# A change to a kernel

A Trainium2 kernel in raw Bass. Each change is traced through the code before it is run; then its result is given, and at the end why.

## The inputs

From the reference program:

~~~python
D_MODEL = 1024
BATCH = 1
SEQ = 256
DEPTH = 2
N_ATTN = (DEPTH + 1) // 2
N_LRU = DEPTH // 2
N_DENSE = (DEPTH + 1) // 2
N_MOE = DEPTH // 2
N_HEADS = 8
HEAD_DIM = D_MODEL // N_HEADS // 2
V_DIM = 2 * HEAD_DIM
Q_BLOCK = 128
SCALE = HEAD_DIM ** -0.5
NEG_INF = -1e30
NUM_BUCKETS = 32
MAX_EXACT = NUM_BUCKETS // 2
MAX_DISTANCE = 128
D_RNN = 1280
N_LRU_BLOCKS = 10
LRU_BLOCK = D_RNN // N_LRU_BLOCKS
CONV_WIDTH = 4
LRU_C = 8.0
D_FF = 2816
N_EXPERTS = 8
TOP_K = 2
D_FF_EXPERT = 3584
NORM_EPS = 1e-6
SUBLN_EPS = 1e-5
kernel_name = "hybrid_diffattn_rglru_moe"
~~~

The reference program's inputs, by name, type and shape:

~~~text
x: float32 [1, 256, 1024]
norm_mix: float32 [2, 1024]
norm_ffn: float32 [2, 1024]
norm_final: float32 [1024]
rel_bias: float32 [32, 8]
attn_w_qkv: float32 [1, 1024, 3072]
attn_w_o: float32 [1, 1024, 1024]
attn_lambda_q1: float32 [1, 64]
attn_lambda_k1: float32 [1, 64]
attn_lambda_q2: float32 [1, 64]
attn_lambda_k2: float32 [1, 64]
attn_subln: float32 [1, 128]
lru_w_in: float32 [1, 1024, 2560]
lru_conv_w: float32 [1, 4, 1280]
lru_conv_b: float32 [1, 1280]
lru_gate_a_w: float32 [1, 10, 128, 128]
lru_gate_a_b: float32 [1, 1280]
lru_gate_x_w: float32 [1, 10, 128, 128]
lru_gate_x_b: float32 [1, 1280]
lru_lambda: float32 [1, 1280]
lru_w_out: float32 [1, 1280, 1024]
ffn_w_gate: float32 [1, 1024, 2816]
ffn_w_up: float32 [1, 1024, 2816]
ffn_w_down: float32 [1, 2816, 1024]
moe_router: float32 [1, 1024, 8]
moe_w_gate: float32 [1, 8, 1024, 3584]
moe_w_up: float32 [1, 8, 1024, 3584]
moe_w_down: float32 [1, 8, 3584, 1024]
~~~

## The kernel

This version passes the check below. Parts that the changes do not touch are left out, as marked.

~~~python
import math
from contextlib import ExitStack
import numpy as np
import concourse.bass as bass
from concourse import mybir
F32 = mybir.dt.float32
F32R = mybir.dt.float32r
BF16 = mybir.dt.bfloat16
I32 = mybir.dt.int32
ALU = mybir.AluOpType
ACT = mybir.ActivationFunctionType
AX_X = mybir.AxisListType.X
# ... lines 13 to 19 left out
def build_trunk(nc, x, norm_mix, norm_ffn, norm_final, rel_bias, w_qkv, w_o, lq1, lk1, lq2, lk2, subln,
                w_in, conv_w, conv_b, ga_w, ga_b, gx_w, gx_b, lam_p, w_out,
                f_gate, f_up, f_down, router, m_gate, m_up, m_down, out):
    _, S, D = x.shape
# ... lines 24 to 31 left out
    R = w_out.shape[1]
    RB = R // P
# ... lines 34 to 80 left out
    P_OUT = len(static)
# ... lines 82 to 128 left out
    with ExitStack() as ctx:
# ... lines 130 to 142 left out
        work = sb("work", [P, 10760])
# ... lines 144 to 244 left out
        squares = work[:, 0:2048].rearrange("p (b n) -> p b n", b=NB)
        y_rows = work[:, 9728:10752]
        x_ring = work[:, 2560:2560 + XR * PIECE].rearrange("p (k n) -> p k n", k=XR)
        def land(n):
            s = land_slot(n)
            return x_ring[:, s, :] if s < XR else w_ring[:, s - XR, :]
        sel16 = sb("sel16", [P, NB, E], BF16)
        ps = ctx.enter_context(nc.psum_tensor("ps", [P, 8, 512], F32))
        GB, UB, TB, D0 = 0, 2, 4, 6
        M0, M1 = 4, 5
        GATE_BANKS = (6, 7, 1, 0, 5)
        LG, POS = 2, 3
        X_BANKS = (2, 3, 4, 5)
        O_BANKS = (3, 6, 3, 4)
        L_BANKS = (1, 2, 3, 4)
        ROOTS = 5
        G_MIX1, G_FFN0, G_FFN1 = KC, 2 * KC, 3 * KC
        landed = [sem(f"landed{s}") for s in range(XR + WR)]
        hi_ready, lo_ready, piece_used = sem("hi_ready"), sem("lo_ready"), sem("piece_used")
        in_x, in_table = [sem(f"in_x{b}") for b in range(NB)], sem("in_table")
        in_small, in_gain, in_lru, in_rel, rel_out = (sem("in_small"), sem("in_gain"),
                                                            sem("in_lru"), sem("in_rel"), sem("rel_out"))
        consts, late_consts = sem("consts"), sem("late_consts")
        dve_link, act_link, pool_link = sem("dve_link"), sem("act_link"), sem("pool_link")
        x_ready, sq_ready, var_ready, root_ready, hn_ready = (sem("x_ready"), sem("sq_ready"), sem("var_ready"),
                                                              sem("root_ready"), sem("hn_ready"))
        xt_ps, xt_hi_ok, xt_lo_ok = sem("xt_ps"), sem("xt_hi_ok"), sem("xt_lo_ok")
        prm_ps, prm_ok, rel_row_ok = sem("prm_ps"), sem("prm_ok"), sem("rel_row_ok")
        in_rows, sub_ok, osq_ok = sem("in_rows"), sem("sub_ok"), sem("osq_ok")
        lam_dot, lam_exp, decay_exp, decay_in = sem("lam_dot"), sem("lam_exp"), sem("decay_exp"), sem("decay_in")
        q_out, k_out, v_out_a, v_out_d = sem("q_out"), sem("k_out"), sem("v_out_a"), sem("v_out_d")
        s_done, masked, exp_done, probs = sem("s_done"), sem("masked"), sem("exp_done"), sem("probs")
        t_done, aT_ok, o_done = sem("t_done"), sem("aT_ok"), sem("o_done")
        ovar, oroot, on_ready = sem("ovar"), sem("oroot"), sem("on_ready")
        fs, fa, ft, fh, fl = sem("f_silu"), sem("f_act"), sem("f_tr"), sem("f_hi"), sem("f_lo")
        xb_zero, gexp_in, gexp_ok = sem("xb_zero"), sem("gexp_in"), sem("gexp_ok")
        cur_ok = sem("cur_ok")
        xb_ok, xc_ok, ri_ps, ri_ok, ix_ok = sem("xb_ok"), sem("xc_ok"), sem("ri_ps"), sem("ri_ok"), sem("ix_ok")
        a_ok = sem("a_ok")
        t_ok, sqt_ok, gelu_ok, y_ok, yh_ok, yl_ok = (sem("t_ok"), sem("sqt_ok"), sem("gelu_ok"), sem("y_ok"),
                                                     sem("yh_ok"), sem("yl_ok"))
        xtf_a, xtf_d, log_ps, sel_ok, pos_ps, route_ok = (sem("xtf_a"), sem("xtf_d"), sem("log_ps"), sem("sel_ok"),
                                                          sem("pos_ps"), sem("route_ok"))
        dl_ok, de_ok, h_hi_ok, h_lo_ok = sem("dl_ok"), sem("de_ok"), sem("h_hi_ok"), sem("h_lo_ok")
        oh_ok, oht_ps, oht_ok = sem("oh_ok"), sem("oht_ps"), sem("oht_ok")
        gat_ps, gat_hi, gat_lo = sem("gat_ps"), sem("gat_hi"), sem("gat_lo")
        es_ok, ea_ok, et_ps, eh_ok, el_ok = sem("es_ok"), sem("ea_ok"), sem("et_ps"), sem("eh_ok"), sem("el_ok")
        ys_hi, ys_lo, sc_ps, sc_ok, out_done = sem("ys_hi"), sem("ys_lo"), sem("sc_ps"), sem("sc_ok"), sem("out_done")
        member_ok, slot_ps, slot_ok, ys_ok = sem("member_ok"), sem("slot_ps"), sem("slot_ok"), sem("ys_ok")
        slot_link, col_ok, y_done = sem("slot_link"), sem("col_ok"), sem("y_done")
        last_ok = sem("last_ok")
        rows_in_h, rows_in_x, x_back = sem("rows_in_h"), sem("rows_in_x"), sem("x_back")
        pool_go = sem("pool_go")
        xg_ok, out_ok = sem("xg_ok"), sem("out_ok")
        hn_b1 = sem("hn_b1")
        sroot_ps, sroot_ok = sem("sroot_ps"), sem("sroot_ok")
        root_ps, gate_raw, ixs_ok = sem("root_ps"), sem("gate_raw"), sem("ixs_ok")
        in_w0, w0_hi, w0_lo, rel_scaled = sem("in_w0"), sem("w0_hi"), sem("w0_lo"), sem("rel_scaled")
        in_g, g_ps, gcol_ok, rw_ok = sem("in_g"), sem("g_ps"), sem("gcol_ok"), sem("rw_ok")
        sum_ps, rstd_ok, hcol_lo = sem("sum_ps"), sem("rstd_ok"), sem("hcol_lo")
        INIT = 32
        block = ctx.enter_context(nc.Block())
        @block.sync
        def _(sp):
            for b in range(NB):
                sp.dma_start(xres[:, b, :], x[0, b * P:(b + 1) * P, :]).then_inc(in_x[b], 16)
            def load(n, src, uses=0):
                if n >= WR:
                    sp.wait_ge(lo_ready, uses * PASS + (n - land_back(n) + 1))
                dst = land(n)[:, 0:src.shape[1] * src.shape[2]]
                sp.dma_start(dst.rearrange("p (c n) -> p c n", c=src.shape[1]), src).then_inc(landed[land_slot(n)], 16)
            for part in range(2):
                sp.dma_start(land(0)[:, 1024 * part:1024 * part + 1024].rearrange("p (c n) -> p c n", c=4),
                             static[0][:, 4 * part:4 * part + 4, :]).then_inc(landed[land_slot(0)] if part else in_w0, 16)
            for n in range(1, WR):
                load(n, static[n])
            for n in range(WR, P_MOE):
                if n == P_IN - 3:
                    sp.wait_ge(on_ready, 4)
                    sp.dma_start(gain[:, :], norm_ffn[1:2, :].to_broadcast([P, D])).then_inc(in_gain, 16)
                    sp.dma_start(wga, ga_w[0].rearrange("n d e -> d n e")).then_inc(in_lru, 16)
                    sp.dma_start(wgx, gx_w[0].rearrange("n d e -> d n e")).then_inc(in_lru, 16)
                load(n, static[n])
            sp.wait_ge(y_ok, 3)
            with nc.sync.Fori(0, E) as p:
                for j, src in enumerate(expert_pieces(p)):
                    load(P_MOE + j, src, uses=p)
            sp.wait_ge(hn_ready, 3)
            sp.dma_start(gain[:, :], norm_final.rearrange("(a n) -> a n", a=1).to_broadcast([P, D])).then_inc(in_gain, 16)
            sp.wait_ge(route_ok, 1)
            total = nc.sync.value_load(passes.bitcast(I32), min_val=E, max_val=E + XP)
            with nc.sync.If(total > E):
                with nc.sync.Fori(E, total) as p:
                    e = nc.sync.value_load(small[0:1, bass.ds(p + (312 - E), 1)].bitcast(I32), min_val=0,
                                           max_val=E - 1)
                    for j, src in enumerate(expert_pieces(e)):
                        load(P_MOE + j, src, uses=p)
            sp.wait_ge(rows_in_x, total * 16 + (INIT - 16))
            sp.dma_start(xres[:, :, :], x_rows[0:S, :].rearrange("(b p) n -> p b n", p=P)).then_inc(x_back, 16)
            for half in range(2):
                o = slice(512 * half, 512 * half + 512)
                sp.wait_ge(hn_ready, 4 + half)
                sp.dma_start(out[0, P:S, o], hn[:, 1, o]).then_inc(out_done, 16)
            sp.wait_ge(out_done, 16 * 2 * NB)
        @block.gpsimd
        def _(pool):
            nc.gpsimd.memset(ident[:, :], 0.0).then_inc(pool_link, 1)
            nc.gpsimd.memset(tri[:, :], 0.0).then_inc(pool_link, 1)
            pool.wait_ge(pool_link, 2)
            nc.gpsimd.affine_select(out=ident[:, :], in_=ident[:, :], compare_op=ALU.not_equal, fill=1.0,
                                    base=0, pattern=[[-1, P]], channel_multiplier=1).then_inc(consts, 1)
            with nc.allow_non_contiguous_dma(reason="small parameters"):
                pool.dma_start(relT, rel_bias.rearrange("b h -> h b")).then_inc(in_table, 16)
                rows = [(conv_w[0, j].rearrange("(n p) -> n p", p=P), RB) for j in range(4)]
                rows += [(a[0].rearrange("(n p) -> n p", p=P), RB) for a in (conv_b, ga_b, gx_b, lam_p)]
                for k, (src, n) in enumerate(rows):
                    pool.dma_start(rows_in[k * RB:k * RB + n, :], src).then_inc(in_rows, 16)
                nc.gpsimd.memset(rel_row[:, 0:P - 1], NEG / SCALE)
                nc.gpsimd.memset(rel_row[:, 3 * P - 1:3 * P], 0.0)
                pool.wait_ge(in_table, 16)
                nc.gpsimd.tensor_scalar(relT, relT, 1.0 / SCALE, None, ALU.mult).then_inc(rel_scaled, 1)
                pool.wait_ge(rel_scaled, 1)
                buckets = [bucket_of(n, BUCKETS, BUCKETS // 2, 128) for n in range(S)]
                single = BUCKETS // 2
                nc.gpsimd.tensor_copy(rel_row[:, P - 1:P - 1 + single], relT[:, 0:single])
                for k in range(single, BUCKETS):
                    n0, n1 = P - 1 + buckets.index(k), P - 1 + S - buckets[::-1].index(k)
                    ins = nc.gpsimd.tensor_copy(rel_row[:, n0:n1], relT[:, k:k + 1].to_broadcast([HEADS, n1 - n0]))
                ins.then_inc(rel_row_ok, 1)
                pool.wait_ge(rel_row_ok, 1)
                pool.dma_start(rel_scratch, rel_row).then_inc(rel_out, 16)
                for k, a in enumerate((lq1, lk1, lq2, lk2)):
                    pool.dma_start(lamv[:, k, :], a[0:1, :].to_broadcast([P, HD])).then_inc(in_small, 16)
                pool.dma_start(rw[:, :, :], router[0].rearrange("(c p) e -> p c e", p=P)).then_inc(in_small, 16)
            pool.wait_ge(rel_out, 16)
            skew = bass.AP(rel_scratch.tensor, 0, [[1, P], [3 * P, HEADS], [1, S]])
            pool.dma_start(bias, skew).then_inc(in_rel, 16)
            nc.gpsimd.affine_select(out=tri[:, :], in_=tri[:, :], compare_op=ALU.is_ge, fill=1.0,
                                    base=0, pattern=[[-1, P]], channel_multiplier=1).then_inc(late_consts, 1)
            nc.gpsimd.memset(ones[:, :], 1.0).then_inc(late_consts, 1)
            nc.gpsimd.iota(iota_s[:, :], pattern=[[1, P]], base=0, channel_multiplier=0,
                           allow_small_or_imprecise_dtypes=True).then_inc(late_consts, 1)
            nc.gpsimd.iota(iota_e, pattern=[[1, E]], base=0, channel_multiplier=0,
                           allow_small_or_imprecise_dtypes=True).then_inc(late_consts, 1)
            for b in range(NB):
                nc.gpsimd.iota(member[:, b, 0:1], pattern=[[1, 1]], base=1 + P * b, channel_multiplier=1,
                               allow_small_or_imprecise_dtypes=True).then_inc(late_consts, 1)
            nc.gpsimd.iota(spare_row, pattern=[[1, 1]], base=1 + S, channel_multiplier=1,
                           allow_small_or_imprecise_dtypes=True).then_inc(late_consts, 1)
            for j in range(RB // 2):
                pool.wait_ge(ri_ok, 2 * j + 2)
                nc.gpsimd.tensor_tensor(ix[:, 2 * j:2 * j + 2, :], ig, xc[:, j % 2], ALU.mult).then_inc(ix_ok, 1)
            pool.wait_ge(ix_ok, RB // 2)
            pool.wait_ge(sqt_ok, 2)
            nc.gpsimd.tensor_tensor(ix[:, RB // 2:RB, :], ix[:, RB // 2:RB, :], hs[:, RB // 2:RB, :],
                                    ALU.mult).then_inc(ixs_ok, 1)
            pool.wait_ge(in_gain, 16)
            for k, (b, o) in enumerate(H_PARTS):
                pool.wait_ge(x_ready, 10 + k)
                nc.gpsimd.tensor_tensor(hn[:, b, o], xres[:, b, o], gain[:, o], ALU.mult).then_inc(xg_ok, 1)
            pool.dma_start(x_rows[0:S, :].rearrange("(b p) n -> p b n", p=P), xres[:, :, :]).then_inc(rows_in_x, 16)
            pool.dma_start(x_rows[S:S + P, :], xres[:, 0, :]).then_inc(rows_in_x, 16)
            pool.wait_ge(hn_ready, 3)
            pool.dma_start(h_rows[0:S, :].rearrange("(b p) n -> p b n", p=P), hn[:, :, :]).then_inc(rows_in_h, 16)
            pool.dma_start(h_rows[S:S + P, :], hn[:, 0, :]).then_inc(rows_in_h, 16)
            def fetch(p):
                pool.wait_ge(slot_ok, p + 2)
# ... lines 412 to 438 left out
        def _(act):
# ... lines 440 to 443 left out
            def hi_upto(n):
                while done[0] <= n:
                    k = done[0]
                    act.wait_ge(landed[land_slot(k)], 16 * landings(k))
                    if k >= half_back(k):
                        act.wait_ge(piece_used, k - half_back(k) + 1)
                    copy(w_hi[:, half_slot(k), :], land(k)).then_inc(hi_ready, 1)
                    done[0] += 1
# ... lines 452 to 524 left out
            hi_upto(3)
            q_evac(0, 0)
            hi_upto(5)
            q_evac(2, 1)
            hi_upto(6)
# ... lines 530 to 532 left out
            hi_upto(7)
# ... lines 534 to 536 left out
            hi_upto(8)
            exps(2)
            aT_out(1)
            hi_upto(9)
# ... lines 541 to 545 left out
            hi_upto(10)
            exps(4)
            aT_out(3)
            hi_upto(11)
            exps(5)
            aT_out(4)
            hi_upto(12)
# ... lines 553 to 558 left out
            hi_upto(13)
# ... lines 560 to 564 left out
            hi_upto(14)
# ... lines 566 to 568 left out
            hi_upto(15)
            xt_sub(10, (2, 5), 4)
            hi_upto(P_FFN + 1)
            act.wait_ge(gcol_ok, 1)
            xt_gain(G_FFN0, range(4), X_BANKS, 12)
            square_sums(1)
            xt_gain(G_FFN0, range(4, 8), X_BANKS, 12)
            hi_upto(P_FFN + 2)
            root(1)
            def aT_split_hi(k, subs):
                act.wait_ge(ft, k + 1)
                b = k % 2
                copy(aT_hi[:, 0:subs, P * b:P * b + P],
                     ps[:, 2 + b, 0:P * subs].rearrange("p (s t) -> p s t", s=subs)).then_inc(fh, 1)
            for i in range(FC + 1):
                last = i == FC
                hi_upto(f_gate_at(i) + 2)
                if i:
                    aT_split_hi(2 * i - 2, 4)
                    aT_split_hi(2 * i - 1, 4)
                hi_upto(f_gate_at(i) + 3)
                act.wait_ge(piece_used, f_gate_at(i) + (1 if last else 2))
                if i == 0:
                    act.wait_ge(rstd_ok, 2)
                for b in range(NB):
                    cols = 256 if last else CW
                    nc.scalar.activation(act_f[:, b, 0:cols], ps[:, b, 0:cols], ACT.Silu,
                                         scale=rstd[:, b:b + 1]).then_inc(fs, 1)
            hi_upto(P_IN)
            aT_split_hi(2 * FC, 2)
            aT_split_hi(2 * FC + 1, 2)
            hi_upto(P_IN + 1)
            hi_upto(P_IN + 2)
            nc.scalar.activation(warm[:, 2:3], nt[:, 0:1], ACT.Sqrt)
            xt_gain(G_MIX1, range(4), L_BANKS, 20)
            square_sum(2, 0)
            xt_gain(G_MIX1, range(4, 8), L_BANKS, 20)
            square_sum(2, 1)
            root(2)
            def recurrence_gates(j):
                act.wait_ge(ri_ps, j + 1)
                if j:
                    act.wait_ge(ix_ok, j)
                else:
                    act.wait_ge(decay_in, 2)
                for m in range(2):
                    b = 2 * j + m
                    nc.scalar.activation(ig[:, m, :], ps[:, 3, 256 * m:256 * m + 256], ACT.Sigmoid,
                                         bias=gxb[:, b:b + 1]).then_inc(ri_ok, 1)
                    nc.scalar.activation(ra[:, b, :], ps[:, 2, 256 * m:256 * m + 256], ACT.Sigmoid,
                                         bias=gab[:, b:b + 1]).then_inc(act_link, 1)
                    links[0] += 1
                act.wait_ge(act_link, links[0])
                for m in range(2):
                    b = 2 * j + m
                    nc.scalar.activation(rt[:, b, :], ra[:, b, :], ACT.Tanh,
                                         scale=decay[:, b:b + 1]).then_inc(t_ok, 1)
            for j in range(RB // 2):
                if j:
                    recurrence_gates(j - 1)
                hi_upto(P_IN + j + 3)
            hi_upto(P_IN + RB // 2 + 3)
            recurrence_gates(RB // 2 - 1)
            act.wait_ge(t_ok, RB)
            for g in range(2):
                n0, n1 = g * RB // 2, (g + 1) * RB // 2
                nc.scalar.activation(hs[:, n0:n1, :], rt[:, n0:n1, :], ACT.Sqrt, scale=-1.0).then_inc(sqt_ok, 1)
            hi_upto(P_IN + RB - 1)
            for b in range(RB):
                nc.scalar.activation(ra[:, b, :], ra[:, b, :], ACT.Exp, scale=decay2[:, b:b + 1]).then_inc(a_ok, 1)
            act.wait_ge(sqt_ok, 2)
            def gelu(j):
                pair = gate[:, 2 * j:2 * j + 2, :]
                act.wait_ge(gate_raw, j + 1)
                nc.scalar.activation(pair, pair, ACT.Gelu_apprx_tanh).then_inc(gelu_ok, 1)
            def y_high(j):
                act.wait_ge(y_ok, j + 1)
                copy(yT_hi[:, 2 * j:2 * j + 2, :], gate[:, 2 * j:2 * j + 2, :]).then_inc(yh_ok, 1)
            gelu(0)
            gelu(1)
            hi_upto(P_OUT)
            y_high(0)
            y_high(1)
            gelu(2)
# ... lines 653 to 661 stand in the diff
            hi_upto(P_MOE)
            nc.scalar.activation(warm[:, 3:4], nt[:, 0:1], ACT.Sqrt)
            act.wait_ge(xt_ps, 29)
            copy(xtf[:, 0:4, 0:P], ps[:, 0, :].rearrange("p (c t) -> p c t", c=4)).then_inc(xtf_a, 1)
            square_sum(3, 0)
            def h_high(k):
                b, o = H_PARTS[k]
                act.wait_ge(xg_ok, k + 1)
                copy(h_hi(b, o), hn[:, b, o]).then_inc(h_hi_ok, 1)
            h_high(0)
            act.wait_ge(xt_ps, 30)
            copy(xtf[:, 0:4, P:S], ps[:, 6, :].rearrange("p (c t) -> p c t", c=4)).then_inc(xtf_a, 1)
            h_high(1)
            act.wait_ge(xt_ps, 31)
            copy(xtf[:, 4:6, P:S], ps[:, 7, 0:256].rearrange("p (c t) -> p c t", c=2)).then_inc(xtf_a, 1)
            h_high(2)
            square_sum(3, 1)
            hi_upto(P_MOE + 1)
            root(3)
            for j, b in enumerate((M0, M1)):
                act.wait_ge(gat_ps, j + 1)
                copy(xt_hi[:, 4 * j:4 * j + 4, 0:P], ps[:, b, :].rearrange("p (c t) -> p c t", c=4)).then_inc(gat_hi, 1)
            hi_upto(P_MOE + 2)
            act.wait_ge(gexp_in, 1)
            nc.scalar.activation(rt_b[8][:, :, 1:2], rt_b[8][:, :, 0:1], ACT.Exp).then_inc(gexp_ok, 1)
            hi_upto(P_MOE + HR - 1)
            act.wait_ge(h_lo_ok, 3)
            for b in range(NB):
                nc.scalar.activation(hn[:, b, :], hn[:, b, :], ACT.Copy, scale=rstd[:, b:b + 1]).then_inc(hn_ready, 1)
            def expert(p, final=False):
                def hi(j):
                    if isinstance(p, int) and j < HR:
                        return
                    n = P_MOE + j
                    act.wait_ge(landed[land_slot(n)], p * (16 * LANDINGS) + 16 * landings(n))
                    act.wait_ge(piece_used, p * PASS + (n - half_back(n) + 1))
                    copy(w_hi[:, half_slot(n), :], land(n)).then_inc(hi_ready, 1)
                def hi_run(a, b):
                    for j in range(a, b + 1):
                        hi(j)
                def eT_split_hi(i):
                    act.wait_ge(et_ps, p * EC + (i + 1))
                    n = WIDTHS[i] // P
                    copy(eT_hi[i % 2][:, 0:n, :].rearrange("p s t -> p (s t)"),
                         ps[:, TB:TB + n // 4, :].rearrange("p a n -> p (a n)")).then_inc(eh_ok, 1)
                def silu(i):
                    act.wait_ge(piece_used, p * PASS + (P_MOE + PLACE["gate", i] + COUNT[i]))
                    if not (isinstance(p, int) and i == 0):
                        act.wait_ge(et_ps, p * EC + i)
                    n = WIDTHS[i]
                    if isinstance(p, int):
                        act.wait_ge(sroot_ok, 1)
                    nc.scalar.activation(act_e[:, 0:n], ps[:, GB:GB + n // 512, :].rearrange("p a n -> p (a n)"),
                                         ACT.Silu, scale=slot_root if isinstance(p, int) else 1.0).then_inc(es_ok, 1)
                hi_run(0, 3)
                if not isinstance(p, int):
                    act.wait_ge(piece_used, p * PASS + P_MOE)
                    act.wait_ge(cur_ok, p)
                    act.wait_ge(rows_in_x, p * 16 + (INIT - 16))
                    nc.scalar.activation(y_rows, ps[:, D0:D0 + 2, :].rearrange("p a n -> p (a n)"), ACT.Copy,
                                         scale=slot_cur[:, 1:2]).then_inc(ys_ok, 1)
                hi_run(4, 5)
                silu(0)
                hi_run(6, 11)
                silu(1)
                hi_run(12, 12)
                eT_split_hi(0)
                hi_run(13, 21)
                silu(2)
                hi_run(22, 22)
                eT_split_hi(1)
                hi_run(23, 33)
                silu(3)
                hi_run(34, 34)
                eT_split_hi(2)
                hi_run(35, 38)
                eT_split_hi(3)
                hi_run(39, 40)
                if not final:
                    for j, b in enumerate((GB + 1, UB + 1)):
# ... lines 742 to 774 left out
        def _(dve):
# ... lines 776 to 782 left out
            def lo_upto(n):
                while done[0] <= n:
                    k = done[0]
                    dve.wait_ge(hi_ready, k + 1)
                    V.tensor_tensor(w_lo[:, half_slot(k), :], land(k), w_hi[:, half_slot(k), :].bitcast(F32),
                                    ALU.subtract).then_inc(lo_ready, 1)
                    done[0] += 1
# ... lines 790 to 826 left out
            def mask(h):
# ... lines 828 to 832 left out
                for c in range(2):
                    for b in range(2):
                        n0, n1 = 256 * (1 - b), 256 + 128 * (1 - b)
                        k = 2 * c + b
                        V.tensor_tensor_reduce(out=ex[:, h % 2, c, n0:n1], in0=ps[:, 4 + c, n0:n1],
# ... lines 838 to 897 left out
            lo_upto(3)
            k_evac(1, 0)
            lo_upto(4)
            mask(0)
            lo_upto(5)
# ... lines 903 to 912 left out
            lo_upto(6)
            mask(2)
            mix(1)
            lo_upto(7)
# ... lines 917 to 924 left out
            lo_upto(8)
            mask(4)
            mix(3)
            lo_upto(9)
# ... lines 929 to 934 left out
            lo_upto(10)
            mask(6)
            mix(5)
            lo_upto(11)
# ... lines 939 to 941 left out
            lo_upto(12)
# ... lines 943 to 947 left out
            lo_upto(14)
            head_norm(1)
            lo_upto(15)
            xt_sub(10, (2, 5), 4)
            lo_upto(P_FFN + 1)
# ... lines 953 to 962 left out
            lo_upto(P_FFN + 2)
# ... lines 964 to 974 left out
                link(V.tensor_tensor(lt[:, 1, :], lt[:, 1, :], lt[:, 2, :], ALU.mult))
                link(V.tensor_tensor(lt[:, 2, :], lt[:, 1, :], lt[:, 1, :], ALU.mult))
                link(V.tensor_scalar(lt[:, 3, :], lt[:, 2, :], 1.0 / 17, None, ALU.mult))
                for k in range(15, 1, -2):
                    link(V.scalar_tensor_tensor(lt[:, 3, :], lt[:, 3, :], 1.0 / k, lt[:, 2, :], ALU.add, ALU.mult))
                link(V.scalar_tensor_tensor(lt[:, 3, :], lt[:, 3, :], 1.0, lt[:, 1, :], ALU.add, ALU.mult))
                link(V.tensor_scalar(lt[:, 4, :], lamp, -1.0, 0.0, ALU.mult, ALU.max))
                link(V.scalar_tensor_tensor(lt[:, 4, :], lt[:, 3, :], 2.0, lt[:, 4, :], ALU.mult, ALU.add))
                V.tensor_scalar(decay, lt[:, 4, :], -4.0, None, ALU.mult).then_inc(decay_in, 1)
                V.tensor_scalar(decay2, lt[:, 4, :], -8.0, None, ALU.mult).then_inc(decay_in, 1)
            for i in range(FC + 1):
                last = i == FC
                lo_upto(f_gate_at(i) + 2)
                if i:
                    aT_split_lo(2 * i - 2, 4)
                    aT_split_lo(2 * i - 1, 4)
                if i == 2:
                    decay_rates()
                up_end = f_up_at(i) + (1 if last else 2)
                lo_upto(up_end + 1)
                dve.wait_ge(piece_used, up_end)
                for b in range(NB):
                    cols = 256 if last else CW
                    dve.wait_ge(fs, 2 * i + b + 1)
                    V.scalar_tensor_tensor(act_f[:, b, 0:cols], ps[:, 2 + b, 0:cols], rstd[:, b:b + 1],
                                           act_f[:, b, 0:cols], ALU.mult, ALU.mult).then_inc(fa, 1)
            lo_upto(P_IN - 1)
            aT_split_lo(2 * FC, 2)
            aT_split_lo(2 * FC + 1, 2)
            lo_upto(P_IN + 1)
            for k in range(3):
                b, half = k % 2, k // 2
                dve.wait_ge(sum_ps, 2 + k)
                add_to_x(4 + 2 * b + half, b, half)
            xt_gain(G_MIX1, range(4), L_BANKS, 20)
            dve.wait_ge(piece_used, P_IN)
            add_to_x(7, 1, 1)
            xt_gain(G_MIX1, range(4, 8), L_BANKS, 20)
            variance(2)
            inverse_root(2)
            V.memset(xb[:, :, 0:3], 0.0).then_inc(xb_zero, 1)
            dve.wait_ge(root_ps, 1)
            link(V.tensor_copy(root_row, ps[:, ROOTS, 0:S]))
            dve.wait_ge(xb_zero, 1)
            def times_root(out, pair):
                return V.tensor_tensor(out, pair, root_row.unsqueeze(1).to_broadcast([P, 2, S]), ALU.mult)
            def bank_pair(bank):
                return ps[:, bank, :].rearrange("p (n t) -> p n t", n=2)
            def gate_value(j):
                dve.wait_ge(piece_used, P_IN + RB // 2 + j + 1)
                times_root(gate[:, 2 * j:2 * j + 2, :], bank_pair(GATE_BANKS[j])).then_inc(gate_raw, 1)
            for j in range(RB // 2):
                dve.wait_ge(piece_used, P_IN + j + 1)
                if j:
                    dve.wait_ge(xc_ok, j)
                    times_root(xb[:, :, 3:3 + S], bank_pair(j % 2)).then_inc(xb_ok, 1)
                else:
                    link(V.tensor_tensor(xb[:, 0, 3:3 + S], ps[:, 0, 0:S], root_row, ALU.mult))
                    V.tensor_tensor(xb[:, 1, 3:3 + S], ps[:, 7, 0:S], root_row, ALU.mult).then_inc(xb_ok, 1)
                dve.wait_ge(xb_ok, j + 1)
                if j >= 2:
                    dve.wait_ge(ri_ps, j - 1)
                    dve.wait_ge(ix_ok, j - 1)
                for m in range(2):
                    b = 2 * j + m
                    V.tensor_scalar(xc[:, j % 2, m, :], xb[:, m, 3:3 + S], cvw[:, 3, b:b + 1], cvb[:, b:b + 1],
                                    ALU.mult, ALU.add).then_inc(dve_link, 1)
                links[0] += 2
                dve.wait_ge(dve_link, links[0])
                for tap in range(3):
                    for m in range(2):
                        b = 2 * j + m
                        ins = V.scalar_tensor_tensor(xc[:, j % 2, m, :], xb[:, m, tap:tap + S], cvw[:, tap, b:b + 1],
                                                     xc[:, j % 2, m, :], ALU.mult, ALU.add)
                        if (tap, m) == (2, 1):
                            ins.then_inc(xc_ok, 1)
                        else:
                            ins.then_inc(dve_link, 1)
                            links[0] += 1
                    if tap < 2:
# ... lines 1055 to 1064 stand in the diff
                    links[0] += 1
                dve.wait_ge(dve_link, links[0])
            def y_product(j):
                pair = gate[:, 2 * j:2 * j + 2, :]
                dve.wait_ge(gelu_ok, j + 1)
                V.tensor_tensor(pair, pair, hs[:, 2 * j:2 * j + 2, :], ALU.mult).then_inc(y_ok, 1)
            def y_low(j):
                dve.wait_ge(yh_ok, j + 1)
                V.tensor_tensor(yT_lo[:, 2 * j:2 * j + 2, :], gate[:, 2 * j:2 * j + 2, :],
                                yT_hi[:, 2 * j:2 * j + 2, :].bitcast(F32), ALU.subtract).then_inc(yl_ok, 1)
            dve.wait_ge(ix_ok, 3)
            dve.wait_ge(sqt_ok, 1)
            link(V.tensor_tensor(ix[:, 0:RB // 2, :], ix[:, 0:RB // 2, :], hs[:, 0:RB // 2, :], ALU.mult))
            dve.wait_ge(sqt_ok, 2)
            gate_value(0)
# ... lines 1080 to 1086 stand in the diff
            lo_upto(P_OUT)
            y_low(0)
            y_low(1)
# ... lines 1090 to 1103 stand in the diff
            add_to_x(2, 0, 0)
            dve.wait_ge(late_consts, 7)
            link(V.tensor_tensor(bound, iota_e.unsqueeze(1).to_broadcast([P, E, E]),
                                 iota_e.unsqueeze(2).to_broadcast([P, E, E]), ALU.is_lt))
            V.tensor_scalar(bound, bound, -TINY, None, ALU.mult).then_inc(dve_link, 1)
            links[0] += 1
            V.memset(slots[:, :, E + XP:E + XP + 1], -1.0)
            V.memset(rt_b[9], 1.0)
            dve.wait_ge(sum_ps, 6)
            add_to_x(3, 0, 1)
            dve.wait_ge(xt_ps, 29)
            V.tensor_copy(xtf[:, 4:8, 0:P], ps[:, 1, :].rearrange("p (c t) -> p c t", c=4)).then_inc(xtf_d, 1)
            dve.wait_ge(sum_ps, 7)
            add_to_x(4, 1, 0)
            def h_low(k):
                b, o = H_PARTS[k]
                dve.wait_ge(h_hi_ok, k + 1)
                V.tensor_tensor(h_lo(b, o), hn[:, b, o], h_hi(b, o).bitcast(F32), ALU.subtract).then_inc(h_lo_ok, 1)
            h_low(0)
            dve.wait_ge(piece_used, P_MOE)
            add_to_x(5, 1, 1)
            dve.wait_ge(xt_ps, 31)
            V.tensor_copy(xtf[:, 6:8, P:S], ps[:, 0, 0:256].rearrange("p (c t) -> p c t", c=2)).then_inc(xtf_d, 1)
            def bc(a):
                return a.to_broadcast([P, NB, E])
            def over_blocks(a):
                return a.unsqueeze(1).to_broadcast([P, NB, E])
            def behind(ins):
                links[0] += 1
                ins.then_inc(dve_link, 1)
            lg, delta, oh1, oh2, comb, sel, tmp = rt_b[0], rt_b[1], rt_b[2], rt_b[3], rt_b[4], rt_b[5], rt_b[6]
            m1, mi = rt_b[7][:, :, 0:1], rt_b[7][:, :, 2:3]
            diff, e2, g1, g2 = (rt_b[8][:, :, k:k + 1] for k in range(4))
            rank = rt_b[11]
            dve.wait_ge(log_ps, 1)
            link(V.tensor_copy(lg, ps[:, LG, 0:NB * E].rearrange("p (b e) -> p b e", b=NB)))
            link(V.tensor_tensor(pair, lg.unsqueeze(2).to_broadcast([P, NB, E, E]),
                                 lg.unsqueeze(3).to_broadcast([P, NB, E, E]), ALU.subtract))
            link(V.tensor_tensor(above, pair, bound.unsqueeze(1).to_broadcast([P, NB, E, E]), ALU.is_gt))
            link(V.tensor_reduce(rank, above, axis=AX_X, op=ALU.add))
            V.tensor_scalar(sel16[:, :, :], rank, 1.5, None, ALU.is_lt).then_inc(sel_ok, 1)
            link(V.tensor_scalar(sel, rank, 1.5, None, ALU.is_lt))
            dve.wait_ge(pos_ps, 1)
            link(V.scalar_tensor_tensor(tmp, ps[:, POS, 0:NB * E].rearrange("p (b e) -> p b e", b=NB), 1.0, sel,
                                        ALU.add, ALU.mult))
            for b in range(NB):
                V.tensor_scalar(onehot[:, b, :], iota_s[:, :], 1.0, tmp[:, b, 0:1], ALU.add,
                                ALU.is_equal).then_inc(oh_ok, 1)
            variance(3)
            h_low(1)
            h_low(2)
            V.tensor_scalar(counts, ps[:, POS, NB * E:(NB + 1) * E], float(P), None, ALU.is_gt).then_inc(hcol_lo, 1)
            inverse_root(3)
            behind(V.tensor_scalar(slots[:, :, 0:E], tmp, -1.0, None, ALU.add))
            link(V.tensor_scalar(oh1, rank, 0.5, None, ALU.is_lt))
            for j, b in enumerate((GB + 1, UB + 1)):
                dve.wait_ge(gat_ps, 3 + j)
                V.tensor_copy(xt_lo[:, 4 * j:4 * j + 4, 0:P],
                              ps[:, b, :].rearrange("p (c t) -> p c t", c=4)).then_inc(gat_lo, 1)
                if j == 0:
                    lo_upto(P_MOE + 1)
            dve.wait_ge(sroot_ps, 1)
            V.tensor_copy(slot_root, ps[:, D0 + 1, 0:1]).then_inc(sroot_ok, 1)
            link(V.tensor_tensor(oh2, sel, oh1, ALU.subtract))
            link(V.tensor_tensor(delta, oh2, oh1, ALU.subtract))
            link(V.tensor_tensor(delta, delta, lg, ALU.mult))
            link(V.tensor_reduce(diff, delta, axis=AX_X, op=ALU.add))
            V.tensor_tensor(diff, diff, rstd.unsqueeze(2), ALU.mult).then_inc(gexp_in, 1)
            lo_upto(P_MOE + HR - 1)
            dve.wait_ge(hcol_lo, 1)
            def gate_weights():
                dve.wait_ge(gexp_ok, 1)
                link(V.tensor_scalar(g1, e2, 1.0, None, ALU.add))
                link(V.reciprocal(g1, g1))
                link(V.tensor_tensor(g2, e2, g1, ALU.mult))
                link(V.tensor_tensor(oh1, oh1, bc(g1), ALU.mult))
                link(V.tensor_tensor(oh2, oh2, bc(g2), ALU.mult))
                link(V.tensor_tensor(comb, oh1, oh2, ALU.add))
                link(V.tensor_copy(combs[:, :, 0:E], comb))
                link(V.tensor_tensor_scan(ranks, rt_b[9][:, 0, :], counts, 0.0, ALU.mult, ALU.add))
# ... lines 1184 to 1320 left out
        def _(pe):
# ... lines 1322 to 1598 left out
            for j in range(RB // 2 - 2):
                pe.wait_ge(yl_ok, j + 1)
                down(P_OUT + j, (2, 3, 4, 5), yT_hi, yT_lo, (2 * j, 2 * j + 1), j == 0, False, None if j else gate_raw)
# ... lines 1602 to 1803 left out
def kernel(**inputs):
# ... lines 1805 to 1810 left out
    for name in _INS:
        a = _np.ascontiguousarray(inputs[name])
        arrays[f"in_{name}_dram"] = a
        args.append(nc.dram_tensor(f"in_{name}_dram", a.shape, _mybir.dt.from_np(a.dtype), kind="ExternalInput").ap())
    out = nc.dram_tensor("out_0_dram", inputs["x"].shape, _mybir.dt.float32, kind="ExternalOutput").ap()
# ... lines 1816 to 1818 left out
~~~

## The check

Each version is built for the chip and then run in the instruction-level simulator with its race detector on. The run must end, and the outputs must be finite and agree with the reference within bounds. A version can fail by a data race, a semaphore race, a deadlock, NaN or inf, wrong values, a read of memory that it has not written, or a refusal by the build. The simulator fills memory that was never written with NaN and refuses most reads of bytes that still belong to an earlier tile.

## Change 1, to the kernel above

~~~diff
--- before.py
+++ after.py
@@ -653,9 +653,8 @@
             gelu(3)
             hi_upto(P_OUT + 1)
             gelu(4)
-            hi_upto(P_OUT + 2)
+            hi_upto(P_OUT + 3)
             y_high(2)
-            hi_upto(P_OUT + 3)
             y_high(3)
             y_high(4)
             hi_upto(P_OUT + 4)
@@ -1055,10 +1054,11 @@
                         dve.wait_ge(dve_link, links[0])
                 lo_upto(P_IN + j + 2)
             lo_upto(P_IN + RB // 2 + 3)
-            def steps(g):
+            def inputs(g):
                 n0, n1 = g * RB // 2, (g + 1) * RB // 2
                 dve.wait_ge(a_ok, n1)
                 link(V.scalar_tensor_tensor(ix[:, n0:n1, :], ra[:, n0:n1, :], 1.0, ix[:, n0:n1, :], ALU.add, ALU.mult))
+            def scans(n0, n1):
                 for n in range(n0, n1):
                     V.tensor_tensor_scan(hs[:, n, :], ra[:, n, :], ix[:, n, :], 0.0, ALU.mult,
                                          ALU.add).then_inc(dve_link, 1)
@@ -1080,7 +1080,8 @@
             gate_value(1)
             lo_upto(P_IN + RB - 1)
             gate_value(2)
-            steps(0)
+            inputs(0)
+            scans(0, RB // 2)
             y_product(0)
             y_product(1)
             gate_value(3)
@@ -1090,14 +1091,17 @@
             gate_value(4)
             lo_upto(P_OUT + 1)
             dve.wait_ge(ixs_ok, 1)
-            steps(1)
+            inputs(1)
+            scans(RB // 2, RB // 2 + 1)
             y_product(2)
             lo_upto(P_OUT + 2)
+            y_low(2)
+            lo_upto(P_OUT + 3)
+            scans(RB // 2 + 1, RB // 2 + 3)
             y_product(3)
-            y_low(2)
+            scans(RB // 2 + 3, RB)
+            y_low(3)
             y_product(4)
-            lo_upto(P_OUT + 3)
-            y_low(3)
             y_low(4)
             lo_upto(P_MOE)
             dve.wait_ge(sum_ps, 5)
~~~

### Trace

1. The hunks in order.
 - Act hunk: `hi_upto(P_OUT + 2)` before `y_high(2)` becomes `hi_upto(P_OUT + 3)`, and the later `hi_upto(P_OUT + 3)` goes. Touches w_hi slots, hi_ready, piece_used, yh_ok.
 - DVE hunk 1: `steps(g)` splits into `inputs(g)` (ix, a_ok, dve_link) and `scans(n0, n1)` (hs, dve_link). The tail `links[0] += 1` and `dve.wait_ge(dve_link, links[0])` stays with `scans`.
 - DVE hunk 2: `steps(0)` becomes `inputs(0)`, `scans(0, 5)`.
 - DVE hunk 3: `steps(1)` becomes `inputs(1)`, `scans(5, 6)`, with `scans(6, 8)` and `scans(8, 10)` later; `y_low(2)` precedes `lo_upto(P_OUT + 3)` and `y_product(3)`; `y_low(3)` precedes `y_product(4)`.

2. Sizes. D_RNN = 1280, P = 128, so RB = 10 and RB // 2 = 5. Pair j covers blocks 2j and 2j+1: pair 2 is 4, 5; pair 3 is 6, 7; pair 4 is 8, 9.

3. Does each product read scanned blocks? `y_product(2)` reads hs 4, 5: block 4 from `scans(0, 5)`, block 5 from `scans(5, 6)`. `y_product(3)` reads 6, 7 after `scans(6, 8)`; `y_product(4)` reads 8, 9 after `scans(8, 10)`. Each scans call increments dve_link per block and waits for the total. The indentation of the kept `links[0] += 1` puts it in the for, the wait outside. All five second-half blocks are covered once.

4. Does the name `inputs` or `n0, n1` break anything? `inputs` is a local inside the DVE function; `kernel(**inputs)` is another scope. `scans` takes n0, n1 as parameters. In `inputs(g)` they are computed. Nothing dangles unless a left-out line calls `steps`; the printed calls are both replaced.

5. Does a scan overwrite hs still needed? hs held the square roots; ix second half is multiplied by `hs[:, RB // 2:RB, :]` on GpSimd, closed by `dve.wait_ge(ixs_ok, 1)` before `inputs(1)`. The first half was multiplied on DVE under a link. Ra is ready by `a_ok` n1 = 10, waited in `inputs(1)`, before every later scan; later scans read ix, covered by the link.

6. Order of semaphores. y_ok increments still go in pair order 0..4: products 0, 1, 2, 3, 4. yl_ok goes 0, 1, 2, 3, 4. So PE's `pe.wait_ge(yl_ok, j + 1)` still means pair j. `sp.wait_ge(y_ok, 3)` still means products 0 to 2.

7. Can the new order deadlock? The DVE sequence after y_product(2): lo P_OUT+2, y_low(2), lo P_OUT+3, product 3, y_low(3), product 4, y_low(4), lo P_MOE. ACT: gelu(4), hi P_OUT+2, hi P_OUT+3, y_high(2), y_high(3), y_high(4), hi P_OUT+4.
 - y_low(2) waits `yh_ok` 3, from y_high(2), which follows hi P_OUT+3 on ACT.
 - hi of P_OUT+3 waits landing and `piece_used, k - half_back(k) + 1`. Which piece that is depends on half_back, which is left out. If it needs a piece whose matmul waits yl_ok 3, there is a cycle.

8. Which piece needs yl_ok 3? The loop `for j in range(RB // 2 - 2)` gives j = 0, 1, 2: piece P_OUT + j with `pe.wait_ge(yl_ok, j + 1)`. P_OUT+2 needs yl_ok 3, P_OUT+1 needs 2, P_OUT needs 1. So a cycle requires half_back(P_OUT+3) = 1 (piece_used P_OUT+3 means piece P_OUT+2 done). Elsewhere hi runs ahead of use: ACT issues `hi_upto(P_IN + j + 3)` after gates j-1, and `hi_upto(f_gate_at(i) + 3)` precedes the wait for piece f_gate_at(i)+1 to be consumed. This second case settles it: hi of f_gate_at+3 is issued before ACT's own silu, and hr of several halves (`HR`) run ahead, so half_back exceeds 1.

9. With half_back 2, hi P_OUT+3 would await piece P_OUT+1, which needs y_low(1) (already past on DVE, before y_product(2)) and lo P_OUT+1 (also earlier). With 3 or more it awaits an earlier one. No cycle through y_low(2).

10. Landing of P_OUT+3: SP waits `lo_ready` of n - land_back(n) + 1. DVE stands at lo P_OUT+2 before y_low(2). The load needs at most an earlier lo, since a ring has more than one slot (prefetch of WR pieces); lo P_OUT+2 is done before y_low(2). Even a land_back of 1 is met. `sp.wait_ge(y_ok, 3)` comes after loads below P_MOE, and y_product(2) precedes y_low(2), so closed as well.

11. y_high(3) and y_high(4): y_high(3) waits y_ok 4, from product 3, after lo P_OUT+3, whose hi is already issued. y_low(3) then waits yh_ok 4, given by y_high(3) with no other wait. y_high(4) needs product 4, after y_low(3); y_low(4) follows. hi P_OUT+4 waits at worst on y_low(3)-related pieces, and comes after. gelu_ok 3 to 5 come before hi P_OUT+2, whose own reuse is no later than P_OUT, with half_back 2.

12. Races: yT_hi and yT_lo pairs are disjoint; each write waits as before. product 3 writes gate pair 3 while y_high(2) reads pair 2: disjoint. GATE_BANKS reads finished earlier.

13. Weighing: the riskiest access is y_low(2) before lo P_OUT+3, closed by ACT issuing hi P_OUT+3 on conditions met earlier. The forecast is a pass, with a deadlock through the unseen half_back as the remaining risk.

Verdict before the run: it passes the check (chance of passing: 86 in 100).

### Result

The version failed with a data race.

~~~text
RaceCondition: Single-core race (core 0)
READ(work) without proper synchronization with prior op WRITE(work) that updates landed0 to 16, but this READ only waited on landed0 >= 0. The prior op is SDMA packets on HWDGE queue of SP (qSPDynamicHW) engines 0,1,2,3,4,5,6,7,8,9,10,11,12,13,14,15 (#70 on engine 0).
Prior Instruction I-198 :  SP DMACopy out=[dt.float32@work_set+2560:[[10760, 128], [512, 4], [1, 512]], R64[SP_bcreg0_lo:SP_bcreg0_hi]] in=[dt.float32@in_moe_w_gate_dram_set:R[SP_tmp_196][[3584, 128], [458752, 4], [1, 512]], R64[SP_bcreg0_lo:SP_bcreg0_hi]] queue=qSPDynamicHW mode=Copy oob_is_err=True cce_op=AluOpType.bypass single_packet=False ant_dge_precooked=True  update:S[landed0]+=16
Current Instruction I-2837 : DVE TensorScalarPtr out=[dt.float32@work_set+9216:[[10760, 128], [1, 256]]] in=[dt.float32@work_set+6656:[[10760, 128], [1, 256]], 0, dt.float32@work_set+4096:[[10760, 128], [1, 256]]] op0=AluOpType.mult reverse0=False op1=AluOpType.add reverse1=False apply_transpose=False is_tensor_scalar_addr=False is_scalar_tensor_tensor=True is_tensor_tensor_scan=True negate_second_output=False  update:S[dve_link]++1
~~~

## Trying a fix

The message says that a DVE scan reads `work` at 6656 and 4096 and writes 9216, unsynchronised with SP's earlier-listed DMA of an expert gate piece into `x_ring`, columns 2560 to 4607. The operand spacing of 2560 puts `ix` likely at 2560, so this is block 6, the first of `scans(RB // 2 + 1, RB // 2 + 3)`. SP starts expert loads after `sp.wait_ge(y_ok, 3)`, which `y_product(2)` satisfies. Formerly `steps(1)` finished every scan before that product; the change puts `scans(6, 8)` and `scans(8, 10)` behind it. A repair must hold the loads until all scans have read `ix` and `ra`. Count 4 leaves blocks 8 and 9 open; count 5, from `y_product(4)`, follows the last scan. Changing the wait keeps the new DVE order.

~~~diff
--- before.py
+++ after.py
@@ -326,5 +326,5 @@
                     sp.dma_start(wgx, gx_w[0].rearrange("n d e -> d n e")).then_inc(in_lru, 16)
                 load(n, static[n])
-            sp.wait_ge(y_ok, 3)
+            sp.wait_ge(y_ok, RB // 2)
             with nc.sync.Fori(0, E) as p:
                 for j, src in enumerate(expert_pieces(p)):
~~~

The fifth `y_ok` increment comes from `y_product(4)`, after DVE has waited on `dve_link` for every scan, so no expert piece can land on scan operands still in use. The new risk is a deadlock, but `y_product(4)` needs only pieces below `P_MOE`, whose loads precede SP's wait. A second reuse of `work`, or a left-out line relying on the old order, remains a small risk. A pass is expected. Chance of passing: 90 in 100.

The patched version passed the check.

The patch cures the fault: the run passes with the expert loads held until the last `y_ok` increment, which follows the last scan. It keeps the whole new DVE and ACT order. It orders slightly more than the hazard needs, since past the last scan SP also waits for `y_low(3)` and `y_product(4)`. That `ix` starts at column 2560, and so that the scan is of block 6, stays an inference from the addresses in the message, because the lines that place `ix` are left out. The overlap does not rest on it: the scan reads columns 4096 to 4351, inside the DMA's 2560 to 4607. The patched version was not run on a chip.

## Why change 1 failed

A DMA that overwrites a buffer must be ordered after every read of the old data. The message reports a read and a DMA write of the same bytes with no order between them. Before the change `steps(1)` waited for its scans ahead of `y_product(2)`, so the third `y_ok` gave that ordering. A chip is exposed too: the Trainium skill's architecture page calls unsynced concurrent access to the same memory a real hazard, and an early load would replace scan inputs.

The trace in hindsight. Step 6 wrote that "`sp.wait_ge(y_ok, 3)` still means products 0 to 2". That is true, but it never asked what the wait protects. Step 10 tested the same line only for deadlock and called it closed, and step 12, the one on races, checked only yT, gate and the GATE_BANKS reads. Step 13 then named a deadlock as the remaining risk, and so missed the race.

The printed code places `x_ring` inside `work` and puts this extra wait directly before the expert loads, although `load` already waits on lo_ready. That suggests that the wait guards other data in that ring. Step 5 checked hs and never asked which DMA could overwrite ix or ra before the late scans. Its line "later scans read ix, covered by the link" claims too much: the link orders the scans after DVE's own write of ix, but does not hold back SP's load.

Step 8 also claimed too much. Issuing `hi_upto(f_gate_at(i) + 3)` before ACT's own wait does not prove that half_back exceeds 1, since PE may consume pieces without that silu. The patched version keeps the same ACT order, with y_low(2) still before `lo_upto(P_OUT + 3)`, and it passed. By step 8's own cycle, half_back(P_OUT + 3) is therefore above 1: the conclusion held, but the argument given did not show it.

To carry over. When accesses are moved later past an instruction whose semaphore increment releases another queue or engine, list what that increment used to imply was finished. Then check the bytes that the released work touches against those of the moved accesses, wherever no other wait orders the two.
